# Reordering the TensorE stream of the differential-attention phase: probability transposes issued ahead of the score matmuls

A Trainium2 kernel in raw Bass, reviewed for correctness before it was run.

## The reference

~~~python
import math
import jax, jax.numpy as jnp
from jax import lax
import numpy as np
D_MODEL = 1024
BATCH = 1
SEQ = 1024
DEPTH = 2
MIX_WIDTH = D_MODEL
A_WIDTH = MIX_WIDTH // 2
B_WIDTH = MIX_WIDTH - A_WIDTH
A_HEADS = 4
A_V_HEAD = A_WIDTH // A_HEADS
A_QK_HEAD = A_V_HEAD // 2
B_HEAD = 64
B_Q_HEADS = B_WIDTH // B_HEAD
B_KV_HEADS = 2
B_REP = B_Q_HEADS // B_KV_HEADS
GRID_W = 64
ROPE_THETA = 10000.0
NUM_BUCKETS = 32
MAX_DISTANCE = 128
Q_BLOCK = 128
EPS = 1e-6
SPLIT_SIZES = [A_WIDTH, A_WIDTH, A_WIDTH, A_WIDTH,
               B_WIDTH, B_KV_HEADS * B_HEAD, B_KV_HEADS * B_HEAD, B_WIDTH]
IN_COLS = sum(SPLIT_SIZES)
SPLIT_POINTS = [int(v) for v in np.cumsum(SPLIT_SIZES)[:-1]]
def rms_norm(x, g):
    xf = x.astype(jnp.float32)
    y = xf * lax.rsqrt(jnp.mean(xf * xf, axis=-1, keepdims=True) + EPS)
    return (y * g.astype(jnp.float32)).astype(x.dtype)
def t5_bucket(rel):
    nb = NUM_BUCKETS // 2
    max_exact = nb // 2
    n = jnp.abs(rel)
    large = max_exact + (jnp.log(jnp.maximum(n, 1).astype(jnp.float32) / max_exact)
                         / math.log(MAX_DISTANCE / max_exact) * (nb - max_exact)).astype(jnp.int32)
    large = jnp.minimum(large, nb - 1)
    return jnp.where(rel > 0, nb, 0) + jnp.where(n < max_exact, n, large)
def axial_rope_angles(n):
    rows = n // GRID_W
    row = jnp.repeat(jnp.arange(rows, dtype=jnp.float32), GRID_W)
    col = jnp.tile(jnp.arange(GRID_W, dtype=jnp.float32), rows)
    axis_dim = B_HEAD // 2
    inv = ROPE_THETA ** (-jnp.arange(0, axis_dim, 2, dtype=jnp.float32) / axis_dim)
    ang = jnp.concatenate([row[:, None] * inv, col[:, None] * inv], axis=-1)
    return jnp.cos(ang), jnp.sin(ang)
def apply_rope(x, cos, sin):
    xf = x.astype(jnp.float32).reshape(*x.shape[:-1], -1, 2)
    x0, x1 = xf[..., 0], xf[..., 1]
    c = cos[None, :, None, :]
    s = sin[None, :, None, :]
    out = jnp.stack([x0 * c - x1 * s, x0 * s + x1 * c], axis=-1).reshape(x.shape)
    return out.astype(x.dtype)
def diff_attention(q, k, v, lam, rel_bias):
    bn, s_len, h, _, d = q.shape
    dv = v.shape[-1]
    nblk = s_len // Q_BLOCK
    q = q * (d ** -0.5)
    qb = q.reshape(bn, nblk, Q_BLOCK, h, 2, d).transpose(1, 4, 0, 3, 2, 5)
    kt = k.transpose(3, 0, 2, 1, 4)
    vt = v.transpose(0, 2, 1, 3)
    kpos = jnp.arange(s_len, dtype=jnp.int32)
    starts = jnp.arange(nblk, dtype=jnp.int32) * Q_BLOCK
    def block(args):
        qblk, start = args
        qpos = start + jnp.arange(Q_BLOCK, dtype=jnp.int32)
        bias = rel_bias[t5_bucket(kpos[None, :] - qpos[:, None])]
        bias = bias.astype(jnp.float32).transpose(2, 0, 1)
        sc = jnp.einsum('cbhqd,cbhkd->cbhqk', qblk, kt).astype(jnp.float32) + bias
        p = jax.nn.softmax(sc, axis=-1)
        a = p[0] - lam * p[1]
        return jnp.einsum('bhqk,bhkv->bhqv', a.astype(vt.dtype), vt)
    o = lax.map(block, (qb, starts))
    return o.transpose(1, 0, 3, 2, 4).reshape(bn, s_len, h, dv)
def gqa_attention(q, k, v):
    bn, s_len, _, d = q.shape
    nblk = s_len // Q_BLOCK
    q = q * (d ** -0.5)
    qb = q.reshape(bn, nblk, Q_BLOCK, B_KV_HEADS, B_REP, d).transpose(1, 0, 3, 4, 2, 5)
    kt = k.transpose(0, 2, 1, 3)
    vt = v.transpose(0, 2, 1, 3)
    def block(qblk):
        sc = jnp.einsum('bgrqd,bgkd->bgrqk', qblk, kt).astype(jnp.float32)
        p = jax.nn.softmax(sc, axis=-1).astype(vt.dtype)
        return jnp.einsum('bgrqk,bgkd->bgrqd', p, vt)
    o = lax.map(block, qb)
    return o.transpose(1, 0, 4, 2, 3, 5).reshape(bn, s_len, B_Q_HEADS * d)
def first_inputs(seed: int = 0) -> dict:
    key = jax.random.key(seed)
    ks = jax.random.split(key, 10)
    f32 = jnp.float32
    x = jax.random.normal(ks[0], (BATCH, SEQ, D_MODEL), f32)
    rel_bias = 0.5 * jax.random.normal(ks[1], (NUM_BUCKETS, A_HEADS), f32)
    pre_norm_g = 1.0 + 0.05 * jax.random.normal(ks[2], (DEPTH, D_MODEL), f32)
    w_in = jax.random.normal(ks[3], (DEPTH, D_MODEL, IN_COLS), f32) * D_MODEL ** -0.5
    diff_lambda = 0.1 * jax.random.normal(ks[4], (DEPTH, 4, A_QK_HEAD), f32)
    diff_subln_g = 1.0 + 0.05 * jax.random.normal(ks[5], (DEPTH, A_V_HEAD), f32)
    q_norm_g = 1.0 + 0.05 * jax.random.normal(ks[6], (DEPTH, B_HEAD), f32)
    k_norm_g = 1.0 + 0.05 * jax.random.normal(ks[7], (DEPTH, B_HEAD), f32)
    w_out = jax.random.normal(ks[8], (DEPTH, MIX_WIDTH, D_MODEL), f32) * MIX_WIDTH ** -0.5
    post_norm_g = 1.0 + 0.05 * jax.random.normal(ks[9], (DEPTH, D_MODEL), f32)
    return {"x": x, "rel_bias": rel_bias, "pre_norm_g": pre_norm_g, "w_in": w_in,
            "diff_lambda": diff_lambda, "diff_subln_g": diff_subln_g,
            "q_norm_g": q_norm_g, "k_norm_g": k_norm_g, "w_out": w_out,
            "post_norm_g": post_norm_g}
def first_block(x, rel_bias, pre_norm_g, w_in, diff_lambda, diff_subln_g, q_norm_g, k_norm_g,
              w_out, post_norm_g):
    bn, s_len, _ = x.shape
    cos, sin = axial_rope_angles(s_len)
    for l in range(DEPTH):
        h = rms_norm(x, pre_norm_g[l])
        proj = h @ w_in[l]
        aq, ak, av, ag, bq, bk, bv, bg = jnp.split(proj, SPLIT_POINTS, axis=-1)
        lam_init = 0.8 - 0.6 * math.exp(-0.3 * l)
        lp = diff_lambda[l].astype(jnp.float32)
        lam = jnp.exp(jnp.sum(lp[0] * lp[1])) - jnp.exp(jnp.sum(lp[2] * lp[3])) + lam_init
        oa = diff_attention(aq.reshape(bn, s_len, A_HEADS, 2, A_QK_HEAD),
                            ak.reshape(bn, s_len, A_HEADS, 2, A_QK_HEAD),
                            av.reshape(bn, s_len, A_HEADS, A_V_HEAD), lam, rel_bias)
        oa = rms_norm(oa, diff_subln_g[l]) * (1.0 - lam_init)
        ya = oa.reshape(bn, s_len, A_WIDTH) * jax.nn.silu(ag)
        q = apply_rope(rms_norm(bq.reshape(bn, s_len, B_Q_HEADS, B_HEAD), q_norm_g[l]), cos, sin)
        k = apply_rope(rms_norm(bk.reshape(bn, s_len, B_KV_HEADS, B_HEAD), k_norm_g[l]), cos, sin)
        ob = gqa_attention(q, k, bv.reshape(bn, s_len, B_KV_HEADS, B_HEAD))
        yb = ob * jax.nn.silu(bg)
        y = jnp.concatenate([ya, yb], axis=-1) @ w_out[l]
        x = x + rms_norm(y, post_norm_g[l])
    return x
D_MIX = D_MODEL
A_WIDTH_2 = D_MIX // 2
A_GROUPS = 8
A_GDIM = A_WIDTH_2 // A_GROUPS
CHUNK = 128
B_HEADS = 8
HEAD_DIM = (D_MIX - A_WIDTH_2) // B_HEADS
B_WIDTH_2 = B_HEADS * HEAD_DIM
IDX_HEADS = 8
IDX_DIM = HEAD_DIM
TOPK_MAX = 256
LN_EPS = 1e-5
ALPHA = (2.0 * DEPTH) ** 0.25
BETA = (8.0 * DEPTH) ** -0.25
SPLITS = (A_WIDTH_2, A_WIDTH_2, A_WIDTH_2, B_WIDTH_2, HEAD_DIM, HEAD_DIM, B_WIDTH_2,
          IDX_HEADS * IDX_DIM, IDX_DIM, IDX_HEADS)
D_IN = sum(SPLITS)
SPLIT_POINTS_2 = tuple(int(p) for p in np.cumsum(SPLITS)[:-1])
def layer_norm(x, g=None, b=None):
    xf = x.astype(jnp.float32)
    mu = jnp.mean(xf, axis=-1, keepdims=True)
    var = jnp.mean(jnp.square(xf - mu), axis=-1, keepdims=True)
    y = (xf - mu) * lax.rsqrt(var + LN_EPS)
    if g is not None:
        y = y * g.astype(jnp.float32) + b.astype(jnp.float32)
    return y.astype(x.dtype)
def rope_tables(positions):
    inv_freq = ROPE_THETA ** (-jnp.arange(0, HEAD_DIM, 2, dtype=jnp.float32) / HEAD_DIM)
    ang = positions.astype(jnp.float32)[..., None] * inv_freq
    return jnp.cos(ang), jnp.sin(ang)
def apply_rope_2(x, cos, sin):
    x1, x2 = jnp.split(x.astype(jnp.float32), 2, axis=-1)
    return jnp.concatenate([x1 * cos - x2 * sin, x2 * cos + x1 * sin], axis=-1).astype(x.dtype)
def spatial_gating_unit(u, v, g_v, b_v, w_s, b_s):
    bn, s, _ = v.shape
    vn = layer_norm(v, g_v, b_v).reshape(bn, s // CHUNK, CHUNK, A_GROUPS, A_GDIM)
    causal = jnp.tril(jnp.ones((CHUNK, CHUNK), dtype=bool))
    w_m = jnp.where(causal[None], w_s, jnp.zeros_like(w_s))
    mixed = jnp.einsum('gts,bcsgd->bctgd', w_m, vn) + b_s.T[:, :, None]
    return u * mixed.reshape(bn, s, A_WIDTH_2)
def sparse_attention(q, k, v, q_idx, k_idx, w_idx):
    bn, s, _, _ = q.shape
    top = min(TOPK_MAX, s // 4)
    n_blk = s // Q_BLOCK
    key_pos = jnp.arange(s)
    attn_scale = HEAD_DIM ** -0.5
    w_scaled = w_idx * (IDX_HEADS ** -0.5)
    gather = jax.vmap(lambda tab, idx: tab[idx])
    def block(i):
        start = i * Q_BLOCK
        qb = lax.dynamic_slice_in_dim(q, start, Q_BLOCK, axis=1)
        qib = lax.dynamic_slice_in_dim(q_idx, start, Q_BLOCK, axis=1)
        wb = lax.dynamic_slice_in_dim(w_scaled, start, Q_BLOCK, axis=1)
        qpos = start + jnp.arange(Q_BLOCK)
        causal = key_pos[None, :] <= qpos[:, None]
        logits = jnp.einsum('bthd,bsd->bths', qib, k_idx) * (IDX_DIM ** -0.5)
        score = jnp.einsum('bth,bths->bts', wb, jax.nn.relu(logits)).astype(jnp.float32)
        score = jnp.where(causal[None], score, -jnp.inf)
        _, idx = lax.top_k(score, top)
        valid = idx <= qpos[None, :, None]
        k_sel = gather(k, idx)
        v_sel = gather(v, idx)
        sc = jnp.einsum('bthd,btkd->bthk', qb, k_sel).astype(jnp.float32) * attn_scale
        sc = jnp.where(valid[:, :, None, :], sc, -jnp.inf)
        p = jax.nn.softmax(sc, axis=-1).astype(v.dtype)
        return jnp.einsum('bthk,btkd->bthd', p, v_sel)
    out = lax.map(block, jnp.arange(n_blk))
    return out.transpose(1, 0, 2, 3, 4).reshape(bn, s, B_WIDTH_2)
def hybrid_layer(x, cond, cos, sin, w_ada, b_ada, w_in, v_norm_g, v_norm_b,
                 w_spatial, b_spatial, w_out, ln_g, ln_b):
    bn, s, _ = x.shape
    mod = cond @ w_ada + b_ada
    shift, scale, gate = jnp.split(mod, 3, axis=-1)
    h = layer_norm(x) * (1.0 + scale[:, None, :]) + shift[:, None, :]
    proj = h @ w_in
    u, v, z_a, q, k, val, z_b, q_idx, k_idx, w_idx = jnp.split(proj, SPLIT_POINTS_2, axis=-1)
    y_a = jax.nn.silu(z_a) * spatial_gating_unit(u, v, v_norm_g, v_norm_b, w_spatial, b_spatial)
    cq, sq = cos[:, :, None, :], sin[:, :, None, :]
    q = apply_rope_2(q.reshape(bn, s, B_HEADS, HEAD_DIM), cq, sq)
    k = apply_rope_2(k, cos, sin)
    q_idx = apply_rope_2(q_idx.reshape(bn, s, IDX_HEADS, IDX_DIM), cq, sq)
    k_idx = apply_rope_2(k_idx, cos, sin)
    y_b = jax.nn.silu(z_b) * sparse_attention(q, k, val, q_idx, k_idx, w_idx)
    y = jnp.concatenate([y_a, y_b], axis=-1) @ w_out
    return layer_norm(ALPHA * x + gate[:, None, :] * y, ln_g, ln_b)
def second_inputs(seed: int = 0) -> dict:
    key = jax.random.key(seed)
    ks = jax.random.split(key, 14)
    f32 = jnp.float32
    x = jax.random.normal(ks[0], (BATCH, SEQ, D_MODEL), f32)
    c = jax.random.normal(ks[1], (BATCH, D_MODEL), f32)
    offs = jax.random.randint(ks[2], (BATCH, 1), 0, 1024, dtype=jnp.int32)
    positions = (offs + jnp.arange(SEQ, dtype=jnp.int32)[None, :]).astype(jnp.int32)
    w_ada = 0.5 * D_MODEL ** -0.5 * jax.random.normal(ks[3], (DEPTH, D_MODEL, 3 * D_MODEL), f32)
    gate_one = jnp.concatenate([jnp.zeros((2 * D_MODEL,), f32), jnp.ones((D_MODEL,), f32)])
    b_ada = gate_one[None] + 0.02 * jax.random.normal(ks[4], (DEPTH, 3 * D_MODEL), f32)
    w_in = D_MODEL ** -0.5 * jax.random.normal(ks[5], (DEPTH, D_MODEL, D_IN), f32)
    v_norm_g = 1.0 + 0.02 * jax.random.normal(ks[6], (DEPTH, A_WIDTH_2), f32)
    v_norm_b = 0.02 * jax.random.normal(ks[7], (DEPTH, A_WIDTH_2), f32)
    w_spatial = CHUNK ** -0.5 * jax.random.normal(ks[8], (DEPTH, A_GROUPS, CHUNK, CHUNK), f32)
    b_spatial = 1.0 + 0.02 * jax.random.normal(ks[9], (DEPTH, A_GROUPS, CHUNK), f32)
    xavier = math.sqrt(2.0 / (D_MIX + D_MODEL))
    w_out = BETA * xavier * jax.random.normal(ks[10], (DEPTH, D_MIX, D_MODEL), f32)
    ln_g = 1.0 + 0.02 * jax.random.normal(ks[11], (DEPTH, D_MODEL), f32)
    ln_b = 0.02 * jax.random.normal(ks[12], (DEPTH, D_MODEL), f32)
    return {"x": x, "c": c, "positions": positions, "w_ada": w_ada, "b_ada": b_ada,
            "w_in": w_in, "v_norm_g": v_norm_g, "v_norm_b": v_norm_b,
            "w_spatial": w_spatial, "b_spatial": b_spatial, "w_out": w_out,
            "ln_g": ln_g, "ln_b": ln_b}
def second_block(x, c, positions, w_ada, b_ada, w_in, v_norm_g, v_norm_b,
              w_spatial, b_spatial, w_out, ln_g, ln_b):
    cos, sin = rope_tables(positions)
    cond = jax.nn.silu(c)
    for l in range(DEPTH):
        x = hybrid_layer(x, cond, cos, sin, w_ada[l], b_ada[l], w_in[l], v_norm_g[l], v_norm_b[l],
                         w_spatial[l], b_spatial[l], w_out[l], ln_g[l], ln_b[l])
    return x
def setup_inputs(seed=0):
    out = dict(first_inputs(seed))
    for name, value in second_inputs(seed + 1).items():
        if name != "x":
            out[name + "_2"] = value
    return out
def reference(
    x, rel_bias, pre_norm_g, w_in, diff_lambda, diff_subln_g, q_norm_g, k_norm_g, w_out,
    post_norm_g, c_2, positions_2, w_ada_2, b_ada_2, w_in_2, v_norm_g_2, v_norm_b_2,
    w_spatial_2, b_spatial_2, w_out_2, ln_g_2, ln_b_2,
):
    x = first_block(
        x, rel_bias, pre_norm_g, w_in, diff_lambda, diff_subln_g, q_norm_g, k_norm_g, w_out,
        post_norm_g,
    )
    return second_block(
        x, c_2, positions_2, w_ada_2, b_ada_2, w_in_2, v_norm_g_2, v_norm_b_2, w_spatial_2,
        b_spatial_2, w_out_2, ln_g_2, ln_b_2,
    )
_drawn_inputs = setup_inputs
def setup_inputs(seed=0):
    import zlib
    import numpy as np
    out = dict(_drawn_inputs(seed))
    spreads = {}
    factors = {'q_norm_g': 8.0,
     'k_norm_g': 8.0,
     'v_norm_g_2': 31.692,
     'v_norm_b_2': 29.407,
     'b_spatial_2': 8.0}
    for name, (base, spread) in spreads.items():
        noise = np.random.default_rng([zlib.crc32(name.encode()), seed]).standard_normal(out[name].shape)
        drawn = base * np.exp(spread * noise) if base else spread * noise
        out[name] = __import__('jax').numpy.asarray(drawn.astype(out[name].dtype))
    for name, factor in factors.items():
        out[name] = (out[name] * factor).astype(out[name].dtype)
    return out
~~~

## The kernel before

This version passed the check below.

Parts that the change does not touch are left out, as marked.

~~~python
import math
from contextlib import ExitStack
import numpy as np
import concourse.bass as bass
from concourse import mybir
ALU = mybir.AluOpType
ACT = mybir.ActivationFunctionType
F32 = mybir.dt.float32
F32R = mybir.dt.float32r
I32 = mybir.dt.int32
BF16 = mybir.dt.bfloat16
I16 = mybir.dt.int16
U16 = mybir.dt.uint16
AX = mybir.AxisListType.X
P = 128
BANK = 512
D = 1024
S = 1024
T = S // P
K = D // P
HALF = S // BANK
DEPTH = 2
HD = 64
A_HEADS = 4
B_HEADS = 8
NUM_BUCKETS = 32
NREL = 2 * S - 1
EPS = 1e-6
LN_EPS = 1e-5
THETA = 10000.0
TOPK = 256
ALPHA = (2.0 * DEPTH) ** 0.25
MASKED = -1e30
EARLY = 2
_named = {}
def unique(name):
    _named[name] = _named.get(name, 0) + 1
    return name if _named[name] == 1 else f"{name}_{_named[name]}"
class Phase:
# ... lines 40 to 47 left out
    def sem(self, name):
        s = self.nc.alloc_semaphore(unique(name))
# ... lines 50 to 60 left out
    def __exit__(self, *exc):
# ... lines 62 to 64 left out
        if exc[0] is None:
            for s in Phase.stale:
                self.nc.release_semaphore(s)
# ... lines 68 to 72 left out
def clear_stale(nc):
# ... lines 74 to 78 left out
    for s in Phase.stale:
        nc.release_semaphore(s)
# ... lines 81 to 88 left out
def rope_tables():
    rows = S // HD
    row = np.repeat(np.arange(rows, dtype=np.float32), 64)
    col = np.tile(np.arange(64, dtype=np.float32), rows)
# ... lines 93 to 115 left out
def build(nc, a, out):
    with ExitStack() as ctx:
        def sb(name, shape, dt=F32, c=ctx):
            return c.enter_context(nc.sbuf_tensor(unique(name), shape, dt))
        ps = ctx.enter_context(nc.psum_tensor("ps", [P, 8, BANK], F32))
# ... lines 121 to 123 left out
        env = dict(ps=ps, ident=ident, ones_mean=ones_mean, nhalf=nhalf, sb=sb,
                   xcur=nc.dram_tensor("xcur", [S, D], F32, kind="Internal").ap(),
                   bias_rows=nc.dram_tensor("bias_rows", [A_HEADS, 2 * S], F32, kind="Internal"),
                   bias_tiles=nc.dram_tensor("bias_tiles", [A_HEADS * P, 2 * S - P], F32, kind="Internal").ap(),
                   gates=nc.dram_tensor("gates", [2, 8, P, BANK], F32, kind="Internal").ap(),
                   ada_sums=nc.dram_tensor("ada_sums", [DEPTH, P, 3 * D], F32, kind="Internal").ap(),
                   gate_rows=nc.dram_tensor("gate_rows", [DEPTH, P, D], F32, kind="Internal").ap(),
# ... lines 131 to 134 left out
                   bias_ready=nc.alloc_semaphore("bias_ready"))
# ... lines 136 to 149 left out
def opening_phase(nc, a, env, x_from, gain_cols, hh, hl, early):
    TWO_PI = 2 * math.pi
# ... lines 152 to 154 left out
    LIMIT = 3.1415925
    ROUND = 1.5 * 2 ** 23
    H = HD // 2
    Q = T // 2
    with ExitStack() as c:
        def sb(name, shape, dt=F32):
            return c.enter_context(nc.sbuf_tensor(unique(name), shape, dt))
# ... lines 162 to 334 left out
class Early:
    def __init__(self, nc, tile, weights):
        self.weights, self.tile = weights, tile
        self.slots = [(tile[:, i, :], nc.alloc_semaphore(unique("early_in"))) for i in range(EARLY)]
# ... lines 339 to 345 left out
def first_project_phase(nc, a, env, l, hh, hl, bq, bkv, aq, ak, av, cos_sin, qk_gain, early):
    ps = env["ps"]
    R = 4
    BQ, BKV, GATE_A, GATE_B, AV, AQ, AK = range(7)
    columns = [(2048, 512), (2560, 256), (1536, 512), (2816, 512), (1024, 512), (0, 512), (512, 512)]
    G = len(columns)
    C = G * K
    into = {BQ: bq, BKV: bkv, GATE_A: ak, GATE_B: aq, AV: av, AQ: aq, AK: ak}
    gates = (GATE_A, GATE_B)
    NH = B_HEADS + 2
    ADA = [(g, k) for g in range(3 * D // BANK) for k in range(K)]
    ADA_FROM = 4
# ... lines 358 to 361 left out
    SQUARES, POWER = opens(BKV), opens(BKV) + 4
    turns_at = {ch: t for t, ch in enumerate([28, 29, 30, 31, 32, 33, 34, 36])}
    with ExitStack() as c:
        def sb(name, shape, dt=F32):
            return c.enter_context(nc.sbuf_tensor(unique(name), shape, dt))
# ... lines 367 to 591 left out
def heads_phase(nc, env, tag, groups, queries, group_of, y_of, bias=None, load=(), ahead=(), gating=()):
    causal = bias is not None
    ps, ident = env["ps"], env["ident"]
    QB, RING, SLOTS, NS = 4, 16, 4, 4
    NP = len(group_of)
    NB, NSB, NG = 2 * T * NP, 4 * NP, len(groups)
    TURN, READ = 8, 13
# ... lines 599 to 625 left out
    START, END = -5, NB + 14
    plan = {g: [] for g in range(START, END + 1)}
    for z, (_, at) in enumerate(stacks):
        plan[at].append(("stack", z, 0))
        plan[at if at < 0 else at + 1].append(("stack", z, 1))
    for n in range(NSB):
        per = tiles(n) // QB
        for j in range(tiles(n)):
            plan[QB * n + TURN + j // per].append(("attn", n, j))
    order = [e for g in range(START, END + 1) for e in plan[g]]
    number = {e: i for i, e in enumerate(order)}
    rank = {e: i for i, e in enumerate([e for e in order if e[0] == "attn"])}
    moved = {e: i + 1 for i, e in enumerate([e for e in order if e[0] == "stack"])}
    last_tile = [number["attn", n, tiles(n) - 1] + 1 for n in range(NSB)]
    last_rank = [rank["attn", n, tiles(n) - 1] + 1 for n in range(NSB)]
    stack_of = {what: z for z, (what, _) in enumerate(stacks)}
    with ExitStack() as c:
        def sb(name, shape, dt=F32):
            return c.enter_context(nc.sbuf_tensor(unique(tag + name), shape, dt))
# ... lines 645 to 677 left out
        with Phase(nc, continued=True) as ph:
# ... lines 679 to 690 left out
            def _(act):
# ... lines 692 to 723 left out
                for g in range(START, END + 1):
                    for e in plan.get(g - 1, []):
                        take(e)
                    n = (g - READ) // QB
# ... lines 728 to 734 left out
            def _(dve):
# ... lines 736 to 769 left out
                for g in range(START, END + 1):
                    if 0 <= g < NB:
                        shift(g)
                    if 1 <= g <= NB:
                        invert(g - 1)
                    for e in plan.get(g - 1, []):
                        take(e)
                    if 1 <= g <= NG:
# ... lines 778 to 810 left out
            def _(pe):
                def turn(e):
                    i = number[e]
                    if i >= 3:
# ... lines 815 to 869 left out
                for g in range(START, END + 1):
                    for e in plan.get(g - 2, []):
                        product(e)
                    if g % 2 and 0 <= g + 1 < NB:
                        scores(g + 1)
                    for e in plan[g]:
                        turn(e)
        return Seam(ph, pv_done, len(rank), o_read, y_done, NP, mixed, len(gating))
def diff_phase(nc, env, aq, ak, av, gate_tiles, neg_lam, gain, first):
    ps, ident = env["ps"], env["ident"]
    QB, ROWS0, ROWS1, SLOTS, NS, NS0 = 4, 10, 3, 4, 4, 16
    NB, NSB = T * A_HEADS, 2 * A_HEADS
    START, END = -2, NB + 13
    plan = {g: [] for g in range(START, END + 1)}
    for h in range(A_HEADS):
        plan[T * h - 1 if h else START] += [("nat", h, w, e) for w in range(2) for e in range(HALF)]
    for n in range(NSB):
        for j in range(T):
            plan[QB * n + 6 + j // 2].append(("attn", n, j))
    order = [e for g in range(START, END + 1) for e in plan[g]]
    number = {e: i for i, e in enumerate(order)}
    rank = {e: i for i, e in enumerate([e for e in order if e[0] == "attn"])}
    part = {e: i for i, e in enumerate([e for e in order if e[0] == "nat"])}
    def turned_all(n):
        return number["attn", n, T - 1] + 1
    def multiplied_all(n):
        return rank["attn", n, T - 1] + 1
    def due(g, delay):
        n, i = divmod(g - delay, QB)
        return n if i == 0 and 0 <= n < NSB else None
    with ExitStack() as c:
        def sb(name, shape, dt=F32):
            return c.enter_context(nc.sbuf_tensor(unique("a_" + name), shape, dt))
        nat = sb("rows", [P, 2, 2, S], F32R)
        vv = sb("values", [P, 2, 2, T, P], F32R)
        bias_t = sb("bias", [P, 2, 2 * S - P])
# ... lines 906 to 921 left out
        with Phase(nc) as ph:
# ... lines 923 to 938 left out
            def _(sp):
# ... lines 940 to 944 left out
                def gate(n):
                    sp.wait_ge(turned, number["nat", n // 2, 1, HALF - 1] + 1)
                    sp.dma_start(gate_at(n), gate_tiles[n].rearrange("p (t c) -> p t c", c=P)).then_inc(gate_in[n // 2], 16)
                if first:
# ... lines 949 to 954 left out
            def _(act):
                def take(e):
                    act.wait_ge(turned, number[e] + 1)
                    if e[0] == "nat":
                        _, h, w, half = e
                        if h >= 1:
                            act.wait_ge(scored, T * h)
                        nc.scalar.activation(nat[:, w, 0, half * BANK:(half + 1) * BANK], ps[:, bank(e), :], ACT.Copy,
                                             scale=scale_of(w)).then_inc(nat_hi, 1)
                        return
# ... lines 965 to 986 left out
                for g in range(START, END + 1):
                    for e in plan.get(g - 1, []):
                        take(e)
                    if due(g, 11) is not None:
# ... lines 991 to 999 left out
            def _(dve):
                def take(e):
                    if e[0] == "nat":
                        _, h, w, half = e
                        cols = slice(half * BANK, (half + 1) * BANK)
                        dve.wait_ge(nat_hi, part[e] + 1)
                        nc.vector.scalar_tensor_tensor(nat[:, w, 1, cols], ps[:, bank(e), :], scale_of(w),
                                                       nat[:, w, 0, cols].bitcast(F32), ALU.mult,
                                                       ALU.subtract).then_inc(nat_lo, 1)
                        return
# ... lines 1010 to 1020 left out
                        dve.wait_ge(exped, 2 * (g - NS + 1))
                    for m, row in ((0, row0(g)), (1, row1(g))):
                        if m == 0 and g >= ROWS0:
                            dve.wait_ge(turned, turned_all((g - ROWS0) // QB))
                        if m == 1 and g >= ROWS1:
                            dve.wait_ge(combined, g - ROWS1 + 1)
                        nc.vector.tensor_tensor_reduce(
                            out=row, in0=ps[:, 2 * m:2 * m + 2, :].rearrange("p b n -> p (b n)"), in1=bias, scale=-1.0,
                            scalar=3.0e38, op0=ALU.add, op1=ALU.min, accum_out=nm[:, g % NS, m:m + 1]).then_inc(shifted, 1)
                def weigh(g):
                    dve.wait_ge(exped, 2 * g + 2)
                    if g >= NS:
                        dve.wait_ge(scaled, g - NS + 1)
                    r = ratio[:, g % NS:g % NS + 1]
                    nc.vector.reciprocal(r, s1[:, g % NS:g % NS + 1]).then_inc(inverted, 1)
                    dve.wait_ge(inverted, g + 1)
                    nc.vector.tensor_scalar(r, s0[:, g % NS0:g % NS0 + 1], neg_lam, r, ALU.mult,
                                            ALU.mult).then_inc(ratio_done, 1)
                def variance(n):
                    sums = s0[:, QB * n % NS0:QB * n % NS0 + QB]
                    if n >= 1:
                        dve.wait_ge(var_done, n)
                    nc.vector.tensor_tensor(sq4[:, :], sums, sums, ALU.mult).then_inc(sq4_done, 1)
                    dve.wait_ge(sq4_done, n + 1)
                    dve.wait_ge(mean_done, n + 1)
                    if n >= 1:
                        dve.wait_ge(diag_done, n)
                    nc.vector.scalar_tensor_tensor(var4[:, :], sq4[:, :], EPS, ps[:, 7, 0:QB], ALU.mult,
                                                   ALU.add).then_inc(var_done, 1)
                def scale_out(n):
                    dve.wait_ge(spread, n + 1)
                    nc.vector.tensor_tensor(osb[:, n % 2, :], osb[:, n % 2, :], ps[:, 7, :],
                                            ALU.mult).then_inc(o_scaled, 1)
                for g in range(START, END + 3):
                    if 2 <= g < NB + 2:
                        weigh(g - 2)
                    for e in plan.get(g - 1, []):
                        take(e)
                    if due(g, 13) is not None:
                        variance(due(g, 13))
                    if due(g, 15) is not None:
                        scale_out(due(g, 15))
                    if 0 <= g < NB:
                        shift(g)
                    h, i = divmod(g, T)
                    if i == 4 and 0 <= h < A_HEADS:
                        dve.wait_ge(v_hi, h + 1)
                        nc.vector.tensor_tensor(vv[:, h % 2, 1, :, :], av[:, :, h * P:(h + 1) * P],
                                                vv[:, h % 2, 0, :, :].bitcast(F32), ALU.subtract).then_inc(v_lo, 1)
            @ph.block.gpsimd
            def _(pool):
                def combine(g):
                    pool.wait_ge(ratio_done, g + 1)
                    nc.gpsimd.tensor_scalar(row1(g), row1(g), ratio[:, g % NS:g % NS + 1], 1.0, ALU.mult,
                                            ALU.mult).then_inc(scaled, 1)
                    pool.wait_ge(scaled, g + 1)
                    nc.gpsimd.tensor_tensor(row0(g), row0(g), row1(g), ALU.add).then_inc(combined, 1)
                def root(n):
                    pool.wait_ge(var_done, n + 1)
                    nc.gpsimd.tensor_tensor(var4[:, :], var4[:, :], env["nhalf"][:, 0:1].broadcast_to([P, QB]),
                                            ALU.pow).then_inc(pow_done, 1)
                    pool.wait_ge(pow_done, n + 1)
                    if n >= 1:
                        pool.wait_ge(spread, n)
                    for i in range(QB):
                        ins = nc.gpsimd.tensor_scalar(dg[:, i * P:(i + 1) * P], ident[:, :], var4[:, i:i + 1], 1.0,
                                                      ALU.mult, ALU.mult)
                    ins.then_inc(diag_done, 1)
                def gate(n):
                    h, s = divmod(n, 2)
                    pool.wait_ge(o_scaled, n + 1)
                    pool.wait_ge(gate_in[h], 32)
                    y = aq[:, QB * s:QB * (s + 1), h * P:(h + 1) * P]
                    nc.gpsimd.tensor_tensor(y, osb[:, n % 2, :].rearrange("p (t c) -> p t c", c=P),
                                            gate_at(n), ALU.mult).then_inc(y_done, 1)
                for g in range(START, END + 3):
                    if 2 <= g < NB + 2:
                        combine(g - 2)
                    if due(g, 13) is not None:
                        root(due(g, 13))
                    if due(g, 15) is not None:
                        gate(due(g, 15))
            @ph.block.tensor
            def _(pe):
                def turn(e):
                    i = number[e]
                    if i >= 2:
                        before = order[i - 2]
                        if before[0] == "nat":
                            pe.wait_ge(nat_lo, part[before] + 1)
                        else:
                            pe.wait_ge(tl_done, rank[before] + 1)
                    if e[0] == "nat":
                        _, h, w, half = e
                        for i in range(QB):
                            mm = nc.tensor.transpose(ps[:, bank(e), i * P:(i + 1) * P],
                                                     (ak if w else aq)[:, QB * half + i, h * P:(h + 1) * P], ident[:, :])
                    else:
                        _, n, j = e
                        if j == 0:
                            pe.wait_ge(combined, QB * (n + 1))
                        for i in range(QB):
                            mm = nc.tensor.transpose(ps[:, bank(e), i * P:(i + 1) * P],
                                                     p0[:, (QB * n + i) % ROWS0, j * P:(j + 1) * P], ident[:, :])
                    mm.then_inc(turned, 1)
                def product(e):
                    if e[0] == "nat":
                        return
                    _, n, j = e
                    kk, h = rank[e], n // 2
                    pe.wait_ge(tl_done, kk + 1)
                    if n % 2 == 0 and j == 0:
                        pe.wait_ge(v_lo, h + 1)
                    if j == 0 and n >= 1:
                        pe.wait_ge(o_read, 2 * n)
                    v_h, v_l = vv[:, h % 2, 0, j, :], vv[:, h % 2, 1, j, :]
                    p_h, p_l = ath[:, kk % SLOTS, :], atl[:, kk % SLOTS, :]
                    nc.tensor.matmul(ps[:, 6, :], v_h, p_h, start=(j == 0), stop=False)
                    nc.tensor.matmul(ps[:, 6, :], v_h, p_l, start=False, stop=False)
                    nc.tensor.matmul(ps[:, 6, :], v_l, p_h, start=False, stop=(j == T - 1)).then_inc(pv_done, 1)
                def scores(g):
                    h, qb = divmod(g, T)
                    if qb == 0:
                        pe.wait_ge(nat_lo, 4 * (h + 1))
                    if g >= 1:
                        pe.wait_ge(shifted, 2 * g)
                    q_cols = slice(qb * P, (qb + 1) * P)
                    for e in range(HALF):
                        k_cols = slice(e * BANK, (e + 1) * BANK)
                        for i, (q, k) in enumerate([(0, 0), (0, 1), (1, 0)]):
                            for m in range(2):
                                rows = slice(m * HD, (m + 1) * HD)
                                mm = nc.tensor.matmul(ps[:, 2 * m + e, :], nat[rows, 0, q, q_cols],
                                                      nat[rows, 1, k, k_cols], start=(i == 0), stop=(i == 2))
                    mm.then_inc(scored, 1)
                def mean(n):
                    pe.wait_ge(o_read, 2 * n + 2)
                    if n >= 1:
                        pe.wait_ge(o_scaled, n)
                    for i in range(QB):
                        mm = nc.tensor.matmul(ps[:, 7, i:i + 1], osq[:, i * P:(i + 1) * P], env["ones_mean"][:, 0:1],
                                              start=True, stop=True)
                    mm.then_inc(mean_done, 1)
                def widen(n):
                    pe.wait_ge(diag_done, n + 1)
                    nc.tensor.matmul(ps[:, 7, :], env["ones_mean"][:, :], dg[:, :], start=True,
                                     stop=True).then_inc(spread, 1)
                for g in range(START, END + 3):
                    for e in plan.get(g - 2, []):
                        product(e)
                    if 0 <= g < NB:
                        scores(g)
                    if due(g, 12) is not None:
                        mean(due(g, 12))
                    if due(g, 14) is not None:
                        widen(due(g, 14))
                    for e in plan.get(g, []):
                        turn(e)
def closing_phase(nc, a, env, source, w_out, x_from, x_to, hh, hl, late, free, post, following, opened, early, mod, seam):
    ps, ident = env["ps"], env["ident"]
    rms = post[0] == "rms"
    centred = following is not None and following[2]
    R, FIRST = 3, 3
    DVE_FULL = K // 2 if rms else 0
    raw, full, rows_of = free[0:R], free[R], free[R + 1:R + len(post)]
    O = len(opened)
    xt, yt, nt = late[0:4], late[4:6], late[6:8]
    with ExitStack() as c:
        def sb(name, shape, dt=F32):
            return c.enter_context(nc.sbuf_tensor(unique(name), shape, dt))
        wh = sb("o_w_hi", [P, K, D], F32R)
        wl = sb("o_w_lo", [P, K, D], F32R)
        ss = sb("o_ss", [P, 2, T])
        st = sb("o_st", [P, 2, 2, 2, 6])
        mv = sb("o_mv", [P, 2, T, 2])
        rstd = sb("o_rstd", [P, 2, T])
        nb = sb("o_shift", [P, 2, T])
        emits = {s: [] for s in range(T + 4)}
        if following is not None:
            for t in range(T):
                emits[t + 2].append(t)
        with Phase(nc, joins=seam.ph) as ph:
            w_in, x_in, stored = ph.sems_of("w_in", R), ph.sems_of("x_in", 4), ph.sems_of("stored", 4)
            (rows_in, src_hi, src_lo, w_hi, w_lo, prod_done, freed, x_new, normed, rows_done, turned, full_act,
             full_dve, out_hi, out_lo, own) = [ph.sem(n) for n in (
                 "rows_in", "src_hi", "src_lo", "w_hi", "w_lo", "prod_done", "freed", "x_new", "normed", "rows_done",
                 "turned", "full_act", "full_dve", "out_hi", "out_lo", "own")]
            squared, var_done, root, shifted = [ph.sems_of(n, 2) for n in ("squared", "var_done", "root", "shifted")]
            part_in, mod_bias, mod_sum, mod_taken, gate_out = [ph.sem(n) for n in (
                "part_in", "mod_bias", "mod_sum", "mod_taken", "gate_out")]
            def tokens(t):
                return slice(t * P, (t + 1) * P)
            def raw_of(k):
                return opened[k][0] if k < O else raw[(k - O) % R]
            def pair(t):
                return ps[:, 2 * (t % 3):2 * (t % 3) + 2, :].rearrange("p b n -> p (b n)")
            def by_tile(chunk):
                return chunk.rearrange("p (t c) -> p t c", c=P)
            def stat(row, e, t):
                return row[:, e, t:t + 1]
            @ph.sync
            def _(sp):
                sp.wait_ge(seam.pv_done, seam.products)
                for k in range(O, K):
                    if k >= O + R:
                        sp.wait_ge(w_lo, k - R + 1)
                    sp.dma_start(raw_of(k), w_out(k)).then_inc(w_in[(k - O) % R], 16)
                    if k == O + R - 1:
                        for line, src in zip(rows_of, post[1:]):
                            sp.dma_start(line, src).then_inc(rows_in, 16)
                        if mod is not None:
                            sp.dma_start(full, row(a["b_ada_2"][mod, 2 * D:])).then_inc(mod_bias, 16)
                if mod is not None:
                    sp.wait_ge(w_lo, K)
                    for i in range(R):
                        sp.dma_start(raw[i], env["ada_sums"][mod, :, i * D:(i + 1) * D]).then_inc(part_in, 16)
                sp.wait_ge(src_lo, K)
                for t in range(4):
                    sp.dma_start(xt[t], x_from[tokens(t), :]).then_inc(x_in[t], 16)
                if early is not None:
                    for ch, (tile, sem) in enumerate(early.slots):
                        sp.dma_start(tile, early.weights(ch)).then_inc(sem, 16)
                for t in range(T):
                    if t == 2 and mod is not None:
                        sp.wait_ge(mod_taken, 4)
                        sp.dma_start(env["gate_rows"][mod], raw[0]).then_inc(gate_out, 16)
                    sp.wait_ge(x_new, t + 1)
                    sp.dma_start(x_to[tokens(t), :], xt[t % 4]).then_inc(stored[t % 4], 16)
                    if t + 4 < T:
                        if following is not None:
                            sp.wait_ge(rows_done, t + 1)
                        sp.wait_ge(stored[t], 16)
                        sp.dma_start(xt[t], x_from[tokens(t + 4), :]).then_inc(x_in[t], 16)
                for t in range(4):
                    sp.wait_ge(stored[t], 32)
                if mod is not None:
                    sp.wait_ge(gate_out, 16)
            @ph.block.scalar
            def _(act):
                def square_y(t):
                    act.wait_ge(prod_done, t + 1)
                    if t >= 2:
                        act.wait_ge(x_new, t - 1)
                    nc.scalar.activation(yt[t % 2], pair(t), ACT.Square, accum_out=stat(ss, 0, t)).then_inc(squared[0], 1)
                def square_x(t):
                    act.wait_ge(x_new, t + 1)
                    if t >= 2:
                        act.wait_ge(turned, t - 1)
                    nc.scalar.activation(nt[t % 2], xt[t % 4], ACT.Square, accum_out=stat(ss, 1, t)).then_inc(squared[1], 1)
                def norm_y(t):
                    act.wait_ge(shifted[0], t + 1)
                    nc.scalar.activation(yt[t % 2], xt[t % 4], ACT.Identity, scale=stat(rstd, 0, t),
                                         bias=stat(nb, 0, t)).then_inc(normed, 1)
                def norm_x(t):
                    if t >= 2:
                        act.wait_ge(turned, t - 1)
                    act.wait_ge(shifted[1] if centred else root[1], t + 1)
                    nc.scalar.activation(nt[t % 2], xt[t % 4], ACT.Identity, scale=stat(rstd, 1, t),
                                         bias=stat(nb, 1, t) if centred else 0.0).then_inc(rows_done, 1)
                def emit(t):
                    scale, shift = following[0], following[1]
                    act.wait_ge(turned, t + 1)
                    if t == 0 and mod is not None:
                        act.wait_ge(mod_taken, 4)
                    if t >= 1:
                        act.wait_ge(out_lo, t)
                    for k in range(K - DVE_FULL):
                        ins = nc.scalar.activation(full[:, k * P:(k + 1) * P], ps[:, 6 + k // 4, k % 4 * P:(k % 4 + 1) * P],
                                                   ACT.Identity, scale=scale[:, k:k + 1],
                                                   bias=0.0 if shift is None else shift[:, k:k + 1])
                    ins.then_inc(full_act, 1)
                    act.wait_ge(full_act, t + 1)
                    if DVE_FULL:
                        act.wait_ge(full_dve, t + 1)
                    nc.scalar.activation(hh[:, :, tokens(t)], full.rearrange("p (k c) -> p k c", c=P),
                                         ACT.Copy).then_inc(out_hi, 1)
                act.wait_ge(seam.pv_done, seam.products)
                act.wait_ge(seam.mixed, seam.gates)
                for k in range(K):
                    if k == K - O:
                        act.wait_ge(w_lo, O)
                    if k == 1:
                        act.wait_ge(seam.y_done, 4 * seam.pairs)
                    nc.scalar.activation(by_tile(hh[:, k, :]), source(k), ACT.Copy).then_inc(src_hi, 1)
                    if k < O:
                        act.wait_ge(opened[k][1], 16)
                    else:
                        act.wait_ge(w_in[(k - O) % R], 16 * ((k - O) // R + 1))
                    nc.scalar.activation(wh[:, k, :], raw_of(k), ACT.Copy).then_inc(w_hi, 1)
                for s in range(T + 4):
                    if rms:
                        if s < T:
                            square_y(s)
                        if following is not None and not centred and 1 <= s <= T:
                            square_x(s - 1)
                    for t in emits[s]:
                        emit(t)
                    if not rms and s < T:
                        norm_y(s)
                    if following is not None and 1 <= s <= T:
                        norm_x(s - 1)
            @ph.block.vector
            def _(dve):
                step = Steps(dve, own)
                def statistics(e, t):
                    for j in range(2):
                        ins = nc.vector.bn_stats(st[:, e, t % 2, j, :], xt[t % 4][:, j * BANK:(j + 1) * BANK])
                    step(ins)
# ... lines 1329 to 1446 left out
            def _(pe):
                def multiply(t, ks):
                    for k in ks:
# ... lines 1450 to 1457 left out
                        if k == K - 1:
                            mm.then_inc(prod_done, 1)
                def turn(t):
                    if following is None:
                        return
# ... lines 1463 to 1486 left out
                for t in range(FIRST, T):
# ... lines 1488 to 1493 left out
                    if t == 4:
                        turn(1)
                    multiply(t, range(K // 2, K))
                    turn({3: 0, 4: 2, 5: 3, 6: 4, 7: 5}[t])
                turn(6)
                turn(7)
def rows_of_1024(*tensors):
    out = []
# ... lines 1502 to 1507 left out
def both_halves(nc, c):
    hh = c.enter_context(nc.sbuf_tensor(unique("hh"), [P, K, S], F32R, side="right"))
    hl = c.enter_context(nc.sbuf_tensor(unique("hl"), [P, K, S], F32R, side="right"))
    return hh, hl
def early_chunks(nc, a, c, name, l, c0):
    tile = c.enter_context(nc.sbuf_tensor(unique("w_early"), [P, EARLY, BANK], F32, side="right"))
    return Early(nc, tile, lambda ch: a[name][l, ch * P:(ch + 1) * P, c0:c0 + BANK])
def opening_rows(nc, c, w_out):
    tile = c.enter_context(nc.sbuf_tensor(unique("o_raw"), [P, 2, D], F32, side="right"))
    return [(tile[:, i, :], w_out(i), nc.alloc_semaphore(unique("opened"))) for i in range(2)]
def first_layer(nc, a, env, l, hs, hh, hl, early, x_from, x_to):
    following = ExitStack()
    with ExitStack() as outer:
        def sb(name, shape, dt=F32, c=outer):
            return c.enter_context(nc.sbuf_tensor(unique(name), shape, dt))
# ... lines 1523 to 1559 left out
def index_project_phase(nc, a, env, l, hh, hl, q_idx, kv, k_wide, v, v_mean, v_var, early):
    ps = env["ps"]
    R = 4
    Q_IDX, V, KEYS = range(3)
# ... lines 1564 to 1566 left out
    G = len(columns)
    C = G * K
# ... lines 1569 to 1572 left out
    with ExitStack() as c:
        def sb(name, shape, dt=F32):
            return c.enter_context(nc.sbuf_tensor(unique(name), shape, dt))
# ... lines 1576 to 1697 left out
def select_project_phase(nc, a, env, l, hh, hl, q, kv, v, v_mean, v_rstd, bs, y, masks, mask_at, early):
    ps, rope2 = env["ps"], env["rope2"]
    R = 3
    Q, GATE_B, GATE_A, U = range(4)
    columns = [1536, 2176, 1024, 0]
    G = len(columns)
    C = G * K
    FIRST, BITS, HALF_RANGE = TOPK // P, 16, 1 << 16
    BY_DVE, BY_ACT = [7, 3, 4, 2], [5, 6]
    ORDER = BY_DVE + BY_ACT
    def opens(g):
        return K * (g + 1) + R - 1
    ROPE_AT, TANH_B, TANH_A = opens(Q) + 1, opens(GATE_B) + 1, opens(GATE_A) + 1
# ... lines 1711 to 1716 left out
    with ExitStack() as c:
        def sb(name, shape, dt=F32):
            return c.enter_context(nc.sbuf_tensor(unique(name), shape, dt))
# ... lines 1720 to 1746 left out
        with Phase(nc) as ph:
# ... lines 1748 to 1774 left out
            def _(act):
# ... lines 1776 to 1807 left out
                for ch in range(C):
# ... lines 1809 to 1815 left out
                    for g in range(G - 1):
                        if ch == opens(g):
                            empty(g)
                    for u in tanh_at.get(ch, []):
                        bend(u)
                    while found < 2 * BITS and found < (ch if ch <= BITS else BITS + 1.25 * (ch - BITS - 2)):
# ... lines 1822 to 1837 left out
            def _(dve):
# ... lines 1839 to 1843 left out
                def after(n):
                    dve.wait_ge(own, n)
                spare_free, turn = [0, 0], [0]
                def count(qb, against, values, op):
                    z = turn[0] % 2
                    turn[0] += 1
                    if spare_free[z]:
                        after(spare_free[z])
# ... lines 1852 to 1934 left out
            def _(pool):
# ... lines 1936 to 1969 left out
                for ch in range(C):
# ... lines 1971 to 1981 left out
                    if 0 <= ch - ROPE_AT < T:
                        rotate_queries(ch - ROPE_AT)
                    for u in tanh_at.get(ch, []):
                        apply_gate(u)
                mask_weights()
# ... lines 1987 to 2018 left out
def index_phase(nc, env, q_idx, k_idx, q_st, masks, mask_at, early):
    ps, ident = env["ps"], env["ident"]
    FIRST = TOPK // P
    LOW = -3.0e38
    NP = B_HEADS // 2
    with ExitStack() as c:
        def sb(name, shape, dt=F32):
            return c.enter_context(nc.sbuf_tensor(unique(name), shape, dt))
        RL = 3
# ... lines 2028 to 2121 left out
def second_layer(nc, a, env, l, hs, hh, hl, early, x_to):
    following = ExitStack()
    with ExitStack() as outer:
        def sb(name, shape, dt=F32, c=outer):
            return c.enter_context(nc.sbuf_tensor(unique(name), shape, dt))
# ... lines 2127 to 2173 left out
_INS = ["x", "rel_bias", "pre_norm_g", "w_in", "diff_lambda", "diff_subln_g", "q_norm_g", "k_norm_g", "w_out",
        "post_norm_g", "c_2", "positions_2", "w_ada_2", "b_ada_2", "w_in_2", "v_norm_g_2", "v_norm_b_2",
        "w_spatial_2", "b_spatial_2", "w_out_2", "ln_g_2", "ln_b_2"]
_CONSTS = {"onehot": bucket_onehot, "cos_sin": rope_tables, "layer_constants": layer_constants,
           "inv_freq": inv_freq}
_LAYOUT = {"w_spatial_2": lambda v: v.transpose(0, 3, 1, 2),
# ... lines 2180 to 2184 left out
_MORE = {"b_ada_cols": "b_ada_2"}
_LAYOUT["b_ada_cols"] = lambda v: v[:, :2 * D].reshape(DEPTH, 2 * K, P).transpose(2, 0, 1)
def kernel(**inputs):
# ... lines 2188 to 2195 left out
    for name in _INS + list(_CONSTS) + list(_MORE):
        v = _CONSTS[name]() if name in _CONSTS else inputs[_MORE.get(name, name)]
        v = _np.ascontiguousarray(v)
        if name in _LAYOUT:
            v = _np.ascontiguousarray(_LAYOUT[name](v))
        arrays[f"in_{name}"] = v
        args[name] = nc.dram_tensor(f"in_{name}", v.shape, _mybir.dt.from_np(v.dtype), kind="ExternalInput").ap()
    out = nc.dram_tensor("out", (S, D), F32, kind="ExternalOutput").ap()
# ... lines 2204 to 2207 left out
~~~

## The change

In each step of `diff_phase`, TensorE should transpose the finished probability tiles before it starts the next block's score matmuls. ScalarE and VectorE then get their `attn` tiles to evacuate earlier, and the value products two steps later wait less. The transposes of the next head's queries and keys (`nat`) stay at the end of the step, after `scores(g)`, because their evacuation overwrites rows that the last scores of the previous head still read. Only the issue order on TensorE changes; the plan, the banks and the semaphores stay as they were.

~~~diff
--- before.py
+++ after.py
@@ -1167,16 +1167,20 @@
                                      stop=True).then_inc(spread, 1)
                 for g in range(START, END + 3):
                     for e in plan.get(g - 2, []):
                         product(e)
+                    for e in plan.get(g, []):
+                        if e[0] == "attn":
+                            turn(e)
                     if 0 <= g < NB:
                         scores(g)
                     if due(g, 12) is not None:
                         mean(due(g, 12))
                     if due(g, 14) is not None:
                         widen(due(g, 14))
                     for e in plan.get(g, []):
-                        turn(e)
+                        if e[0] == "nat":
+                            turn(e)
 def closing_phase(nc, a, env, source, w_out, x_from, x_to, hh, hl, late, free, post, following, opened, early, mod, seam):
     ps, ident = env["ps"], env["ident"]
     rms = post[0] == "rms"
     centred = following is not None and following[2]
~~~

## The check

The check is the build for the chip, then a run in the instruction-level simulator with its race detector on. The run must end, and the outputs must be finite and agree with the reference within bounds. The ways it can end:

A. it passes
B. a data race: two accesses to the same memory (SBUF, PSUM or DRAM) that nothing orders, a PSUM bank conflict among them
C. a semaphore race: a wait that different increments can meet, or an increment or clear that is not ordered with a wait and can change what the wait sees
D. deadlock or hang: instructions wait on each other for ever, whether the build finds the cycle, the simulator stops, or the run times out
E. NaN or inf turns up in an output or on the way
F. wrong values: finite, but they differ from the reference by more than the check allows
G. a read of memory that was never written or still holds another tile's data, or an access out of bounds
H. the build refuses the kernel: no space, an operand or instruction that the hardware rules do not allow, or a check of the builder such as low-precision accumulation
I. the chip stops the program with an error

## The review, before the run

The change splits one loop of `turn(e)` in two. The counts on `turned`, and those on `nat_lo` in the turns, come from `order`, so the first question is whether TensorE still issues turns in that order.

**How the order is built.** `plan[T * h - 1 if h else START]` receives the four `nat` entries of head h, which puts them at steps -2, 7, 15 and 23. Afterwards `plan[QB * n + 6 + j // 2].append(("attn", n, j))` adds two `attn` entries to each of steps 6 to 37. Steps 7, 15 and 23 therefore hold both kinds, with `nat` first. The numbers are:
- 0–3: `nat` of head 0 (step -2)
- 4, 5: `attn(0,0)`, `attn(0,1)` (step 6)
- 6–9: `nat(1,0,0)`, `nat(1,0,1)`, `nat(1,1,0)`, `nat(1,1,1)` (step 7)
- 10, 11: `attn(0,2)`, `attn(0,3)` (step 7)

The new stream issues 10 and 11 before 6–9. `order`, `number` and `part` are untouched.

**Step 7 on TensorE (least trust).**
- `plan[5]` is empty, so there are no products. The first instruction is `turn(attn(0,2))`, with i = 10.
- Its guard is `before = order[i - 2]`, that is `order[8]` = `nat(1,1,0)`, whose `part` is 6. It executes `pe.wait_ge(nat_lo, part[before] + 1)`, so it waits for `nat_lo >= 7`.
- At that point `nat_lo` is 4, from head 0 only.
- The seventh increment comes from VectorE's `take(nat(1,1,0))`, which waits for `nat_hi >= 7`.
- ScalarE gives that `nat_hi` increment only after `act.wait_ge(turned, number[e] + 1)`, here `turned >= 9`.
- `turned` is 6. The missing increments belong to the `nat` turns, which now stand later in the same in-order TensorE stream.

TensorE thus waits for its own later work. No other code shown increments `nat_lo`.

A second cycle closes the same way. VectorE reaches those takes at its step 8, after `shift(7)`, which needs `scores(7)`. That is also behind the blocked turn, as is the `act.wait_ge(scored, T * h)` in the `nat` take, which needs `scored >= 8` against 7. VectorE, ScalarE and GpSimd then drain to their own waits and stop.

**What would follow without the guard.** The seventh `turned` increment would come from `attn(0,2)`, while ScalarE's wait for 7 means `nat(1,0,0)`. Evacuation would pair with the wrong transpose.

**Steps before 7.**
- Step -2 has only `nat`, so its order is unchanged.
- Step 6 moves `attn(0,0)` and `attn(0,1)` ahead of `scores(6)`. Their guards are `nat_lo >= 3` and `>= 4`, already met by head 0.
- `pe.wait_ge(combined, 4)` at step 6 needs `combine(3)`, hence `weigh(3)` at VectorE step 5. VectorE gets there after `shift(4)`, which needs nothing from TensorE later than `scores(4)`. No cycle.

**Other suspicions.**
- Steps with only `attn`: the relative order of turns is unchanged, so guards and bank reuse hold.
- `scores`, `mean` and `widen` keep their waits on `shifted`, `o_read`, `o_scaled` and `diag_done`. Turns use neither the score banks 0–3 nor banks 6 and 7, since they alternate by two through `bank(e)`, which is not shown.
- `p0` reuse: VectorE still waits for `turned_all` before rewriting a row. Earlier turns only help.
- PSUM: the guard that hangs also prevents an overwrite of an unread bank, so no race precedes the stop.
- Shapes, dtypes, allocation and numerics are unchanged. Nothing new is uninitialised or out of bounds.

The run should stop in the first `diff_phase`, at the first mixed step, before any output is written. Steps 15 and 23 have the same fault.

Chances: A 1%, B 1%, C 2%, D 94%, E 0.3%, F 1%, G 0.3%, H 0.2%, I 0.2%.

Forecast: D.

## The result

The version deadlocked.

~~~text
DeadlockException: Deadlock detected!
simulate(): machine quiescent with 52 timeline(s) still parked — deadlock:
  core 0 I-3023: parked on SemWait { wait: SyncWait { sync_type: semaphore, id: 159, ant_name: Some("a_shifted"), wait_mode: sem_ge_imm, wait_value: Some(16), wait_reg: None }, receive_overhead_ns: 0 }
  core 0 I-3085: parked on SemWait { wait: SyncWait { sync_type: semaphore, id: 157, ant_name: Some("a_turned"), wait_mode: sem_ge_imm, wait_value: Some(7), wait_reg: None }, receive_overhead_ns: 4 }
  core 0 I-3559: parked on SemWait { wait: SyncWait { sync_type: semaphore, id: 158, ant_name: Some("a_scored"), wait_mode: sem_ge_imm, wait_value: Some(8), wait_reg: None }, receive_overhead_ns: 11 }
  core 0 I-4081: parked on SemWait { wait: SyncWait { sync_type: semaphore, id: 162, ant_name: Some("a_ratio_done"), wait_mode: sem_ge_imm, wait_value: Some(7), wait_reg: None }, receive_overhead_ns: 35 }
  core 0 I-4083: parked on DeviceAcquire { device: Engine { engine: Pool, component: WAIT_STAGE }, role: OTHER, parts: DeviceParts { mask: 65535, mode: 0 } }
  core 0 I-4085: parked on DeviceAcquire { device: Engine { engine: Pool, component: WAIT_STAGE }, role: OTHER, parts: DeviceParts { mask: 65535, mode: 0 } }
  core 0 I-4087: parked on DeviceAcquire { device: Engine { engine: Pool, component: WAIT_STAGE }, role: OTHER, parts: DeviceParts { mask: 65535, mode: 0 } }
  core 0 I-4089: parked on DeviceAcquire { device: Engine { engine: Pool, component: WAIT_STAGE }, role: OTHER, parts: DeviceParts { mask: 65535, mode: 0 } }
  core 0 I-4091: parked on DeviceAcquire { device: Engine { engine: Pool, component: WAIT_STAGE }, role: OTHER, parts: DeviceParts { mask: 65535, mode: 0 } }
  core 0 I-4093: parked on DeviceAcquire { device: Engine { engine: Pool, component: WAIT_STAGE }, role: OTHER, parts: DeviceParts { mask: 65535, mode: 0 } }
  core 0 I-4095: parked on DeviceAcquire { device: Engine { engine: Pool, component: WAIT_STAGE }, role: OTHER, parts: DeviceParts { mask: 65535, mode: 0 } }
  core 0 I-4097: parked on DeviceAcquire { device: Engine { engine: Pool, component: WAIT_STAGE }, role: OTHER, parts: DeviceParts { mask: 65535, mode: 0 } }
  core 0 I-4105: parked on DeviceAcquire { device: Engine { engine: Pool, component: ISSUE_QUEUE }, role: OTHER, parts: DeviceParts { mask: 65535, mode: 0 } }
  core 0 I-4394: parked on DeviceAcquire { device: Engine { engine: PE, component: WAIT_STAGE }, role: OTHER, parts: DeviceParts { mask: 65535, mode: 0 } }
  core 0 I-4394: parked on
~~~

## The repair

A later version passed the same check. Against the failing version:

~~~diff
--- before.py
+++ after.py
@@ -875,23 +875,23 @@
                     for e in plan[g]:
                         turn(e)
         return Seam(ph, pv_done, len(rank), o_read, y_done, NP, mixed, len(gating))
 def diff_phase(nc, env, aq, ak, av, gate_tiles, neg_lam, gain, first):
     ps, ident = env["ps"], env["ident"]
     QB, ROWS0, ROWS1, SLOTS, NS, NS0 = 4, 10, 3, 4, 4, 16
     NB, NSB = T * A_HEADS, 2 * A_HEADS
     START, END = -2, NB + 13
     plan = {g: [] for g in range(START, END + 1)}
-    for h in range(A_HEADS):
-        plan[T * h - 1 if h else START] += [("nat", h, w, e) for w in range(2) for e in range(HALF)]
     for n in range(NSB):
         for j in range(T):
             plan[QB * n + 6 + j // 2].append(("attn", n, j))
+    for h in range(A_HEADS):
+        plan[T * h - 1 if h else START] += [("nat", h, w, e) for w in range(2) for e in range(HALF)]
     order = [e for g in range(START, END + 1) for e in plan[g]]
     number = {e: i for i, e in enumerate(order)}
     rank = {e: i for i, e in enumerate([e for e in order if e[0] == "attn"])}
     part = {e: i for i, e in enumerate([e for e in order if e[0] == "nat"])}
     def turned_all(n):
         return number["attn", n, T - 1] + 1
     def multiplied_all(n):
         return rank["attn", n, T - 1] + 1
     def due(g, delay):
~~~

## Which parts matter

Each of these was run through the same check:

- only the part of the repair at lines 889 to 889 (from `order = [e for g in range(START, END + 1) for e in plan[g]]`) of the failing version: deadlocked, as before

## Why

**The fault.** The change alters the order in which TensorE issues the turns, but not the order in which they are numbered. `order = [e for g in range(START, END + 1) for e in plan[g]]` flattens the plan. In `plan` the `nat` entries of a step were added before its `attn` entries. Steps 7, 15 and 23 hold both kinds. The new loops issue `attn` first there, under `if e[0] == "attn":`, and `nat` only after `scores(g)`.

**Numbers.**
- The `nat` entries of head 0 are 0–3.
- Step 6 holds `attn(0,0)` and `attn(0,1)` as 4 and 5.
- Step 7 holds the four `nat` entries of head 1 as 6–9, then `attn(0,2)` and `attn(0,3)` as 10 and 11.

**Code order on TensorE in step 7.** First comes `turn(attn(0,2))`, then `turn(attn(0,3))`, then `scores(7)`, then the four `nat` turns. The first of these is the waiter and the last are the holders, all in one in-order stream.

**The cycle.**
- The guard takes `before = order[i - 2]`, which is `order[8]`, `nat(1,1,0)`, with `part` 6. So `pe.wait_ge(nat_lo, part[before] + 1)` asks for 7, while `nat_lo` is 4.
- VectorE's `nat` take follows ScalarE's, by `dve.wait_ge(nat_hi, part[e] + 1)`.
- ScalarE's take of `nat(1,0,0)` follows its transpose, by `act.wait_ge(turned, number[e] + 1)`, which is 7.
- `turned` stands at 6. The seventh increment lies behind the blocked instruction.

**The tool's message.** The printed waits fit these counts.
- `a_turned` 7 is ScalarE's wait for `nat(1,0,0)`.
- `a_scored` 8 is consistent with VectorE at `shift(7)`, since `scores(7)` is behind the block. The wait inside `shift` is left out.
- `a_ratio_done` 7 is GpSimd at `combine(6)`. `weigh(6)` belongs to VectorE's step 8, which is never reached.
- `a_shifted` 16 fits a count of 14 after `shift(6)`.

**The repair.** It moves the two `nat` lines of the plan behind the `attn` loop. Step 7 then numbers `attn(0,2)` and `attn(0,3)` as 6 and 7, and the `nat` entries as 8–11. The guard of `attn(0,2)` becomes `order[4]`, `attn(0,0)`, that is `tl_done >= 1`. `nat(1,0,0)` waits for `attn(0,2)`. ScalarE and VectorE walk the same `plan[g - 1]`, so their takes change order as well.

Issue order, numbers and takes agree again. This is a cure: no wait was dropped, the waited-for values follow the new numbers, and the earlier issue of the `attn` transposes stays. Moving those turns ahead of `scores` was therefore not in itself the fault.

**The part run.** Line 889 is where the two lines are inserted. The run with that part alone still deadlocked. Read as insertion without removal, every `nat` entry stands twice in the plan. The dictionaries keep the last index, so `nat(0,0,0)` becomes number 4 and its guard is `order[2]`, `nat(0,1,0)`, with `part` 6. The first turn would already wait for `nat_lo >= 7`. The removal is thus as necessary as the insertion. Removal alone was not run.

**Not settled.** The listing breaks off in TensorE's entries, so the wait on `nat_lo` is never printed. The engine that owns the `a_shifted` wait is not shown either. The dump of the part run is not given.

## On a chip

A chip would hang as well: the `nat_lo` increment that TensorE waits for depends on `nat` transposes that stand later in its own stream. The Trainium skill's tensor-engine page lets only weight loads move ahead while matmuls stay in program order, and its page on debugging hangs lists unsatisfiable semaphore waits among the causes of a hang. No run on a chip is shown.

## The review in hindsight

The review was right in both letter and cause. The deciding step was to write out the numbers of the mixed step and to note that "The new stream issues 10 and 11 before 6–9. `order`, `number` and `part` are untouched." From there the guard of number 10 gave `order[8]`, `nat(1,1,0)`, and so `nat_lo >= 7` against 4.

Two wait values that it named reappear in the tool text: 7 on `turned` and 8 on `scored`. The counts of 6 and 7 that it gave for them are not printed, but fit. It also cleared step 6, where the `attn` turns move ahead of `scores(6)`. The repaired version keeps that move and passes.

It found no real fault elsewhere and made no false claim that the runs contradict. Its remark that steps 15 and 23 share the fault follows from the same arithmetic, but the failing run never got that far.

## What to carry to other kernels

When waits are computed from a position in a planned list, the issue order on the producing engine must be exactly that list's order. After splitting or filtering the issue loop, list the entries of every step that mixes kinds, and check that each guard names something issued earlier. If the issue order should change, change the list itself, so that numbers, guards and consumers move together. An entry must be moved, not added a second time: here the insertion alone still deadlocked.
